# A change to a kernel

A Trainium2 kernel in Tile. Each change is traced through the code before it is run; then its result is given, and at the end why.

## The inputs

From the reference program:

~~~python
D_MODEL = 1024
BATCH = 1
SEQ = 512
DEPTH = 2
HEAD_DIM = 64
ROT_DIM = HEAD_DIM // 4
ROPE_THETA = 500000.0
Q_BLOCK = 128
EPS = 1e-6
NEG = -1e30
PLE_DIM = 256
DA_HEADS = 4
DA_QK = DA_HEADS * 2 * HEAD_DIM
DA_VDIM = 2 * HEAD_DIM
DA_WIDTH = DA_HEADS * DA_VDIM
DSA_HEADS = 8
DSA_WIDTH = DSA_HEADS * HEAD_DIM
IDX_HEADS = 8
IDX_DIM = 64
DSA_TOPK_MAX = 256
NSA_GROUPS = 2
NSA_HPG = 4
NSA_HEADS = NSA_GROUPS * NSA_HPG
NSA_WIDTH = NSA_HEADS * HEAD_DIM
KV_C = NSA_GROUPS * HEAD_DIM
CMP_LEN = 32
CMP_STRIDE = 16
CMP_HIDDEN = 128
SLC_BLOCK = 64
SLC_TOPN_MAX = 16
WINDOW = 512
FORCE_SCORE = 1e4
BRANCH_WIDTH = 512
N_BRANCH = 3
IN_SPLITS = (
    DA_QK, DA_QK, DA_WIDTH, BRANCH_WIDTH,
    DSA_WIDTH, HEAD_DIM, HEAD_DIM, BRANCH_WIDTH,
    IDX_HEADS * IDX_DIM, IDX_DIM, IDX_HEADS,
    NSA_WIDTH, KV_C, KV_C, KV_C, KV_C, KV_C, KV_C,
    BRANCH_WIDTH, NSA_HEADS * 3,
    N_BRANCH * D_MODEL,
)
N_IN = sum(IN_SPLITS)
kernel_name = "hybrid_diff_dsa_nsa_trunk"
def setup_inputs(seed: int = 0) -> dict:
    key = jax.random.key(seed)
    ks = jax.random.split(key, 20)
    def nrm(k, shape, scale):
        return jax.random.normal(k, shape, jnp.float32) * scale
    L, D = DEPTH, D_MODEL
    return {
        "x": nrm(ks[0], (BATCH, SEQ, D), 1.0),
        "p": nrm(ks[1], (DEPTH, BATCH, SEQ, PLE_DIM), 1.0),
        "positions": jnp.broadcast_to(jnp.arange(SEQ, dtype=jnp.int32)[None, :], (BATCH, SEQ)),
        "norm_g": 1.0 + nrm(ks[2], (L, D), 0.02),
        "w_in": nrm(ks[3], (L, D, N_IN), D ** -0.5),
        "diff_lambda": nrm(ks[4], (L, 4, HEAD_DIM), 0.1),
        "diff_subln_g": 1.0 + nrm(ks[5], (L, DA_VDIM), 0.02),
        "cmp_pe_k": nrm(ks[6], (L, CMP_LEN, HEAD_DIM), 0.1),
        "cmp_w1_k": nrm(ks[7], (L, CMP_LEN, HEAD_DIM, CMP_HIDDEN), (CMP_LEN * HEAD_DIM) ** -0.5),
        "cmp_w2_k": nrm(ks[8], (L, CMP_HIDDEN, HEAD_DIM), CMP_HIDDEN ** -0.5),
        "cmp_pe_v": nrm(ks[9], (L, CMP_LEN, HEAD_DIM), 0.1),
        "cmp_w1_v": nrm(ks[10], (L, CMP_LEN, HEAD_DIM, CMP_HIDDEN), (CMP_LEN * HEAD_DIM) ** -0.5),
        "cmp_w2_v": nrm(ks[11], (L, CMP_HIDDEN, HEAD_DIM), CMP_HIDDEN ** -0.5),
        "w_up": nrm(ks[12], (L, N_BRANCH, BRANCH_WIDTH, D), BRANCH_WIDTH ** -0.5),
        "w_out": nrm(ks[13], (L, D, D), D ** -0.5),
        "ple_norm_g": 1.0 + nrm(ks[14], (L, D), 0.02),
        "w_ple": nrm(ks[15], (L, PLE_DIM, D), PLE_DIM ** -0.5),
        "w_ple_gate": nrm(ks[16], (L, D, D), D ** -0.5),
        "final_norm_g": 1.0 + nrm(ks[17], (D,), 0.02),
    }
def setup_inputs(seed=0):
    import zlib
    import numpy as np
    out = dict(_drawn_inputs(seed))
    spreads = {}
    factors = {'norm_g': 3.873,
     'diff_subln_g': 8.0,
     'cmp_pe_k': 8.0,
     'cmp_w1_k': 3.009,
     'cmp_w2_k': 2.949,
     'cmp_pe_v': 5.053,
     'ple_norm_g': 117.28,
     'final_norm_g': 23.841}
    for name, (base, spread) in spreads.items():
        noise = np.random.default_rng([zlib.crc32(name.encode()), seed]).standard_normal(out[name].shape)
        drawn = base * np.exp(spread * noise) if base else spread * noise
        out[name] = __import__('jax').numpy.asarray(drawn.astype(out[name].dtype))
    for name, factor in factors.items():
        out[name] = (out[name] * factor).astype(out[name].dtype)
    return out
~~~

## The kernel

This version passes the check below. Parts that the changes do not touch are left out, as marked.

~~~python
import itertools
import math
import numpy as np
import concourse.bacc as bacc
import concourse.bass as bass
import concourse.tile as tile
from concourse import mybir
from concourse._compat import with_exitstack
from concourse.bass_utils import run_bass_kernel_spmd
F32 = mybir.dt.float32
F32R = mybir.dt.float32r
I32 = mybir.dt.int32
AF = mybir.ActivationFunctionType
ALU = mybir.AluOpType
AX = mybir.AxisListType
L, D, S, P = 2, 1024, 512, 128
KT, NQ = D // P, S // P
EPS = 1e-6
NEG = -1e30
USED = -3e38
NCMP, CW = 31, 32
ROUNDS = 16
NQB = 6
PV_LAG = 3
POOL_OUT = (2, 5)
A_TOPK = (0, 0, 1, 1)
C_TOPK = (0, 0, 1, 1)
NRAW = 4
NWS = 4
NKB = 10
THETA = 500000.0
SPLITS = (
# ... lines 33 to 38 left out
OFF = {}
# ... lines 40 to 43 left out
def _cols(name, lo=0, n=None):
    o, w = OFF[name]
    return np.arange(o + lo, o + lo + (w - lo if n is None else n))
CPERM = np.concatenate([np.arange((g * 4 + t) * 64, (g * 4 + t) * 64 + 64) for t in range(4) for g in range(2)])
# ... lines 48 to 67 left out
FT = _feature_tiles()
UNIT = {k: i for i, k in enumerate(FT)}
# ... lines 70 to 77 left out
NU = len(UNIT)
TOKC = np.concatenate([_cols("i_w"), _cols("c_bg"), _cols("b_v"), _cols("c_vs"), _cols("c_vw")])
NTOK = len(TOKC)
SM = {}
# ... lines 82 to 86 left out
NSM = _o
CO = {}
# ... lines 89 to 92 left out
NCO = _o
SWAP = list(range(8, 16)) + list(range(8)) + list(range(16, 32))
def _parts(value, widths):
    out, rest = [], value
    for bits in widths:
        e = math.floor(math.log2(abs(rest)))
        q = 2.0 ** (e - bits + 1)
        part = math.floor(rest / q) * q
        out.append(float(part))
        rest -= part
    out.append(float(np.float32(rest)))
    return out
class View:
    __slots__ = ("tile", "steps", "cells")
    def __init__(self, tile, steps, cells):
        self.tile, self.steps, self.cells = tile, steps, cells
    @property
    def shape(self):
        return self.cells.shape
    def __getitem__(self, key):
        return View(self.tile, self.steps + (("getitem", key, None),), self.cells[key])
    def rearrange(self, pattern, **sizes):
        return View(self.tile, self.steps + (("rearrange", pattern, sizes),),
                    _rearranged(self.cells, pattern, sizes))
    def bitcast(self, dt):
        return View(self.tile, self.steps + (("bitcast", dt, None),), self.cells)
    def to_broadcast(self, shape):
        return View(self.tile, self.steps + (("broadcast", shape, None),), np.broadcast_to(self.cells, shape))
    def box(self):
        a, b = int(self.cells[(0,) * self.cells.ndim]), int(self.cells[(-1,) * self.cells.ndim])
        w = self.tile.width
        return a // w, b // w, a % w, b % w
    def columns(self):
        n = 1
        for c in self.cells.shape[1:]:
            n *= c
        return n
    def put_down(self):
        x = self.tile.put_down()
        for kind, a, b in self.steps:
            if kind == "getitem":
                x = x[a]
            elif kind == "rearrange":
                x = x.rearrange(a, **b)
            elif kind == "bitcast":
                x = x.bitcast(a)
            else:
                x = x.to_broadcast(a)
        return x
# ... lines 142 to 175 left out
_CELLS = {}
class Plan:
    class Tile:
        __slots__ = ("pool", "shape", "dt", "name", "ring", "uses", "end", "slot", "real", "width",
                     "writes", "reads", "space", "users", "filler")
        def put_down(self):
            if self.real is None:
                if self.space == "dram":
                    self.real = self.pool.tile(list(self.shape), self.dt, name=self.name)
                else:
                    self.real = self.pool.tile(list(self.shape), self.dt, tag="%s%d" % (self.ring, self.slot),
                                               name=self.name, bufs=1)
            return self.real
    class Op:
        __slots__ = ("engines", "call", "args", "kw", "ins", "outs", "us", "after", "left", "next",
                     "ready", "rank", "tiles", "start", "lag", "engine", "seq")
    class Engine:
        def __init__(self, plan, names):
            self.plan, self.names = plan, names
        def __getattr__(self, call):
            return lambda *args, **kw: self.plan.add(self.names, call, args, kw)
    def __init__(self, tc):
        self.nc, self.tc = tc.nc, tc
        self.ops, self.rings, self.size = [], {}, {}
        self.shift = 0
        self.sine = None
    def engine(self, *names):
        return Plan.Engine(self, names)
    def tile(self, pool, shape, dt, name, ring, bufs, space="sbuf"):
# ... lines 205 to 216 left out
        return View(t, (), _CELLS[t.shape])
    def add(self, names, call, args, kw):
        op = Plan.Op()
        op.engines, op.call, op.args, op.kw = names, call, args, kw
# ... lines 221 to 225 left out
        op.outs = [x for x in outs if isinstance(x, View)]
        op.ins = [x for x in list(args[1:]) + list(kw.values())
                  if isinstance(x, View) and not any(x is o for o in outs[1:])]
        op.seq = len(self.ops)
        op.rank = op.seq + self.shift
        op.next, op.ready, op.start = [], 0.0, None
        op.after = set()
        op.us, op.lag = self.cost(names[0], op)
        for x in op.ins:
            box = x.box()
            for b, w in x.tile.writes:
                if self.meet(b, box):
                    op.after.add(w)
        for x in op.outs:
            box, t = x.box(), x.tile
            for line in (t.writes, t.reads):
                for b, w in line:
                    if self.meet(b, box):
                        op.after.add(w)
        for x in op.ins:
            x.tile.reads.append((x.box(), op))
        for x in op.outs:
            box, t = x.box(), x.tile
            t.writes = [(b, w) for b, w in t.writes if not self.within(b, box)] + [(box, op)]
            t.reads = [(b, w) for b, w in t.reads if not self.within(b, box) or w is op]
        func = next((a for a in args if isinstance(a, AF)), None)
        if func == AF.Sin:
            self.sine = op
        elif func in (AF.Exp, AF.Tanh) and self.sine is not None:
            op.after.add(self.sine)
        if names[0] == "tensor":
            t = op.outs[0].tile
            if t.filler is not None:
                op.after.add(t.filler)
            t.filler = op
        op.after.discard(op)
        op.tiles = {id(x.tile): x.tile for x in op.ins + op.outs}
        op.left = len(op.after)
        for t in op.tiles.values():
            t.uses += 1
            if t.space != "dram":
                t.users.append(op)
                op.left += 1
        for a in op.after:
            a.next.append(op)
        self.ops.append(op)
        return op
    @staticmethod
    def meet(a, b):
        return a[0] <= b[1] and b[0] <= a[1] and a[2] <= b[3] and b[2] <= a[3]
    @staticmethod
    def within(a, b):
        return b[0] <= a[0] and a[1] <= b[1] and b[2] <= a[2] and a[3] <= b[3]
    def cost(self, engine, op):
        if op.call == "dma_start":
            return 0.65, 2.4
        n = max(x.columns() for x in op.ins + op.outs)
        psum = any(x.tile.space == "psum" for x in op.ins + op.outs)
        if engine == "tensor":
            if op.call == "transpose":
                return 0.109, 0.25
            n = op.outs[0].columns()
            if op.ins[0].tile.dt == F32R:
                return max(0.112, 0.0135 + 0.000418 * n), 0.25
            return 2 * max(0.112, 0.0135 + n / 1200.0), 0.25
        if engine == "vector":
            us = 0.15 + n / 960.0
            if n >= 128 and not psum and len(op.ins) > 1:
                us *= 1.25
            if op.call == "tensor_tensor_reduce":
                us += 0.08
            if op.call == "match_replace":
                us += 0.08
            return us, 0.08
        if engine == "scalar":
            if op.call == "copy":
                us = 0.16 + 0.00084 * n + (0.0 if psum else 0.03)
            else:
                us = 0.30 + 0.00080 * n
            if op.kw.get("accum_out") is not None:
                us += 0.19
            return us, 0.08
        if op.call == "tensor_tensor":
            return 0.08 + 0.00248 * n, 0.08
        return 0.1 + 0.00115 * n, 0.08
    def put_down(self):
        names = ("tensor", "vector", "scalar", "gpsimd", "sync")
        free = dict.fromkeys(names, 0.0)
        can = {e: [] for e in names}
        slots = {r: [(0.0, k) for k in range(self.size[r])] for r in self.rings}
        line = {r: list(t) for r, t in self.rings.items()}
        def enter(op):
            if op.left == 0:
                for e in op.engines:
                    can[e].append(op)
        def give(ring):
            while line[ring] and slots[ring]:
                t = line[ring].pop(0)
                at, t.slot = min(slots[ring])
                slots[ring].remove((at, t.slot))
                for op in t.users:
                    op.ready = max(op.ready, at)
                    op.left -= 1
                    enter(op)
        for r in line:
            give(r)
        done = 0
        while done < len(self.ops):
            best = None
            for e in names:
                pick = None
                for op in can[e]:
                    at = max(free[e], op.ready)
                    if pick is None or (at, op.rank) < (pick[0], pick[1].rank):
                        pick = (at, op)
                if pick and (best is None or pick[0] < best[0]):
                    best = (pick[0], e, pick[1])
            if best is None:
                raise RuntimeError("the plan is stuck")
            at, e, op = best
            us, lag = (op.us, op.lag) if e == op.engines[0] else self.cost(e, op)
            op.engine, op.start = e, at
            free[e] = at + us
            for x in op.engines:
                can[x].remove(op)
            done += 1
            end = at + us + lag
            for o in op.next:
                o.ready = max(o.ready, at + us if o.engines == (e,) and op.call != "dma_start" else end)
                o.left -= 1
                enter(o)
            for t in op.tiles.values():
                t.uses -= 1
                t.end = max(t.end, end)
                if t.uses == 0 and t.space != "dram":
                    slots[t.ring].append((t.end, t.slot))
                    give(t.ring)
        E = mybir.EngineType
        with self.tc.manual_schedule(engines={E.PE, E.DVE, E.Activation, E.Pool, E.SP}):
            for op in sorted(self.ops, key=lambda o: (o.start, o.seq)):
                real = [a.put_down() if isinstance(a, View) else a for a in op.args]
                kw = {k: a.put_down() if isinstance(a, View) else a for k, a in op.kw.items()}
                getattr(getattr(self.nc, op.engine), op.call)(*real, **kw)
@with_exitstack
def trunk_kernel(ctx, tc, xT, pT, pos, freq, W, WK, small, con, out):
    nc = tc.nc
    plan = Plan(tc)
    V, G, A, T, SY = [plan.engine(e) for e in ("vector", "gpsimd", "scalar", "tensor", "sync")]
    VG = plan.engine("gpsimd", "vector")
    PS = bass.MemoryType.PSUM
    Q_LO, ROPE_ADD, BR_LO = G, V, V
    cp = ctx.enter_context(tc.tile_pool(name="cp", bufs=1))
    lp = ctx.enter_context(tc.tile_pool(name="lp", bufs=1))
    bp = ctx.enter_context(tc.tile_pool(name="bp", bufs=8))
    wp = ctx.enter_context(tc.tile_pool(name="wp", bufs=2))
    sp = ctx.enter_context(tc.tile_pool(name="sp", bufs=4))
    pp = ctx.enter_context(tc.tile_pool(name="pp", bufs=3, space=PS))
    dp = ctx.enter_context(tc.tile_pool(name="dp", bufs=1, space=bass.MemoryType.DRAM))
    uid = [0]
    def nm(s):
        uid[0] += 1
        return "%s_%d" % (s, uid[0])
    def sb(tag, shape=(P, S), dt=F32, pool=None, bufs=None):
        bufs = bufs or {id(bp): 8, id(wp): 2}.get(id(pool), 4)
        return plan.tile(pool or sp, shape, dt, nm(tag), tag, bufs)
    def ps(tag, bufs):
        return plan.tile(pp, (P, S), F32, nm(tag), tag, bufs, "psum")
    def const(name, shape, dt=F32):
        return plan.tile(cp, shape, dt, nm(name), name, 1)
    def dram(name):
        return plan.tile(dp, (P, S), F32, nm(name), name, 1, "dram")
    def mm_ps():
        return ps("mm", 3)
    def at_ps():
        return ps("at", 5)
    sc_ps = tr_ps = pv_ps = at_ps
    def tmp(dt=F32):
        return sb("t", dt=dt, bufs=5)
    def f(t):
        return t.bitcast(F32)
    posi = const("posi", [P, NQ], I32)
    A.dma_start(posi, pos)
    inv = const("inv", [P, 8], F32)
    A.dma_start(inv, freq)
    consts = const("consts", [P, NCO], F32)
    ident = consts[:, CO["ident"][0] : CO["ident"][1]]
    mask = consts[:, CO["mask"][0] : CO["mask"][1]]
    cmask = consts[:, CO["cmask"][0] : CO["cmask"][1]]
    valid = consts[:, CO["valid"][0] : CO["valid"][1]]
    ones = const("ones", [P, P], F32)
    V.memset(ones, 1.0)
    def rsqrt(y, v, n):
        h = sb("ni", (P, n), I32, bufs=2)
        t = sb("nt", (P, n), bufs=2)
        V.tensor_scalar(h, v.bitcast(I32), 1, None, ALU.logical_shift_right)
        V.tensor_scalar(y.bitcast(I32), h, -1.0, 1597463007.0, ALU.mult, ALU.add)
        for _ in range(3):
            V.tensor_tensor(t, y, y, ALU.mult)
            V.scalar_tensor_tensor(t, t, -0.5, v, ALU.mult, ALU.mult)
            V.scalar_tensor_tensor(y, t, 1.5, y, ALU.add, ALU.mult)
    def square(sums, x):
        sq = tmp()
        A.activation(sq, x, AF.Square)
        sums["n"] = sums.get("n", 0) + 1
        if 1 < sums["n"] < KT:
            before = sums.get("acc", sums.get("last"))
            if "acc" not in sums:
                sums["acc"] = sb("g", bufs=3)
            V.tensor_tensor(sums["acc"], before, sq, ALU.add)
        sums["last"] = sq
    def rms_stats(sums):
        pst = tr_ps()
        for b in range(NQ):
            c = slice(b * P, (b + 1) * P)
            T.matmul(pst[:, b : b + 1], sums["acc"][:, c], ones[:, 0:1], start=True, stop=False)
            T.matmul(pst[:, b : b + 1], sums["last"][:, c], ones[:, 0:1], start=False, stop=True)
        ms = sb("ms", (P, NQ), bufs=2)
        V.tensor_scalar(ms, pst[:, 0:NQ], 1.0 / D, EPS, ALU.mult, ALU.add)
        rstd = sb("rstd", (P, NQ), bufs=2)
        rsqrt(rstd, ms, NQ)
        prb = tr_ps()
        dg = tmp()
        for b in range(NQ):
            V.tensor_scalar(dg[:, b * P : (b + 1) * P], ident, rstd[:, b : b + 1], None, ALU.mult)
        T.matmul(prb, ones, dg, start=True, stop=True)
        R = sb("R", bufs=1)
        A.copy(R, prb)
        return rstd, R, prb
    def load_raw(src):
        raw = sb("raw", (P, S), pool=wp, bufs=NRAW)
        SY.dma_start(raw[:, : src.shape[1]], src)
        return raw
    def weights(src, n):
        his, los = [], []
        step = S // n * n
        for c in range(0, src.shape[1], step):
            w = min(step, src.shape[1] - c)
            raw = load_raw(src[:, c : c + w])
            hi = sb("whi", (P, S), F32R, pool=wp, bufs=NWS)
            lo = sb("wlo", (P, S), F32R, pool=wp, bufs=NWS)
            A.copy(hi[:, :w], raw[:, :w])
            VG.tensor_tensor(lo[:, :w], raw[:, :w], f(hi)[:, :w], ALU.subtract)
            his += [hi[:, k : k + n] for k in range(0, w, n)]
            los += [lo[:, k : k + n] for k in range(0, w, n)]
# ... lines 470 to 473 left out
    MAGIC = 12582912.0
    PI = 3.1415925
# ... lines 476 to 479 left out
    def angles():
# ... lines 481 to 483 left out
        for period, widths in ((2 * math.pi * 4096, (7,) * 7), (2 * math.pi, (12, 12))):
# ... lines 485 to 487 left out
            for part in _parts(period, widths):
                V.scalar_tensor_tensor(ang, kk, -part, ang, ALU.mult, ALU.add)
        V.tensor_scalar(ang, ang, PI, -PI, ALU.min, ALU.max)
        A.activation(sin8, ang, AF.Sin)
        V.tensor_scalar(kk, ang, -1.0, None, ALU.mult)
        V.tensor_tensor(kk, kk, ang, ALU.max)
        V.tensor_scalar(kk, kk, -1.0, math.pi / 2, ALU.mult, ALU.add)
        A.activation(cos8, kk, AF.Sin)
# ... lines 496 to 517 left out
    sums = {}
    for l in range(L):
        sm = plan.tile(lp, (P, NSM), F32, nm("small"), "small", 1)
        A.dma_start(sm, small[l])
        def par(name, a=0, n=None):
            s0, s1 = SM[name]
            return sm[:, s0 + a : (s1 if n is None else s0 + a + n)]
        have = {}
# ... lines 526 to 540 left out
        def scaled_split(xs, gname):
            his, los = [], []
            for d in range(KT):
                hi = sb("HI", dt=F32R, pool=bp)
                lo = sb("LO", dt=F32R, pool=bp)
                g = par(gname, d, 1)
                A.activation(hi, xs[d], AF.Copy, scale=g)
                V.scalar_tensor_tensor(lo, xs[d], g, f(hi), ALU.mult, ALU.subtract)
                his.append(hi)
                los.append(lo)
            return his, los
        HI, LO = scaled_split(xs, "ng")
        if l == 0:
            angles()
        def tok_product(pieces, n, evac, banks):
            banks = [bank() for bank in banks]
            for q in range(4):
                hi, lo = weights(pieces[q], n)
                for b in range(NQ):
                    c = slice(b * P, (b + 1) * P)
                    for k in range(2):
                        kt = 2 * q + k
                        T.matmul(banks[b][:, :n], HI[kt][:, c], hi[k], start=kt == 0, stop=False)
                        T.matmul(banks[b][:, :n], LO[kt][:, c], hi[k], start=False, stop=False)
                        T.matmul(banks[b][:, :n], HI[kt][:, c], lo[k], start=False, stop=kt == KT - 1)
                        yield 3 * n / 2400.0
            for b in range(NQ):
                evac(b, banks[b])
        def statistics():
            if l == 0:
                for t in xs:
                    square(sums, t)
            rstd, R, _ = rms_stats(sums)
            if l == 0:
                Cr, Sr = rope_tables(R)
            else:
                Cr, Sr = sb("cosb", bufs=1), sb("sinb", bufs=1)
                for t, b in ((Cr, base[0]), (Sr, base[1])):
                    A.dma_start(t, b)
                    V.tensor_tensor(t, t, R, ALU.mult)
            rhalf = sb("rhalf", (P, NQ), bufs=1)
            V.tensor_scalar(rhalf, rstd, 0.5, None, ALU.mult)
            have.update(rstd=rstd, R=R, Cr=Cr, Sr=Sr, rhalf=rhalf)
        iw = sb("iw", (P, NQ, 8), bufs=1)
        gate = sb("gate", (P, NQ, 24), bufs=1)
        BV = [sb("BV%d" % b, (P, 3, 64), F32R, bufs=1) for b in range(NQ)]
        VS = [sb("VS%d" % b, (P, 4, 64), F32R, bufs=1) for b in range(NQ)]
        VW = [sb("VW%d" % b, (P, 4, 64), F32R, bufs=1) for b in range(NQ)]
        def evac_tok(b, bank):
            r, rhalf = have["rstd"][:, b : b + 1], have["rhalf"]
            V.tensor_scalar(iw[:, b, :], bank[:, 0:8], r, 8.0 ** -0.5 * 64.0 ** -0.5, ALU.mult, ALU.mult)
            A.activation(gate[:, b, :], bank[:, 8:32], AF.Tanh, scale=rhalf[:, b : b + 1])
            A.activation(BV[b][:, 0, :], bank[:, 32:96], AF.Copy, scale=r)
            V.tensor_copy(BV[b][:, 2, :], f(BV[b])[:, 0, :])
            V.scalar_tensor_tensor(BV[b][:, 1, :], bank[:, 32:96], r, f(BV[b])[:, 0, :], ALU.mult, ALU.subtract)
            for dst, c in ((VS[b], 96), (VW[b], 224)):
                src = bank[:, c : c + 128].rearrange("p (g d) -> p g d", g=2)
                A.activation(dst[:, 0:4:3, :], src, AF.Copy, scale=r)
                V.scalar_tensor_tensor(dst[:, 1:3, :], src, r, f(dst)[:, 0:4:3, :], ALU.mult, ALU.subtract)
        def product(dst, wh, wl, xh, xl):
            n = len(wh)
            for k in range(n):
                T.matmul(dst, wh[k], xh[k], start=k == 0, stop=False)
                T.matmul(dst, wh[k], xl[k], start=False, stop=False)
                T.matmul(dst, wl[k], xh[k], start=False, stop=k == n - 1)
                yield 0.65
        def proj(key, xh=None, xl=None):
            hi, lo = have.pop("w", None) or weights(W[l, UNIT[key]], P)
            p = mm_ps()
            yield from product(p, hi, lo, xh or HI, xl or LO)
            return p
        def result(gen):
            while True:
                try:
                    next(gen)
                except StopIteration as e:
                    return e.value
        def rope(p):
            z, sh = tmp(), tmp()
            V.stream_shuffle(sh, p, SWAP)
            V.tensor_tensor(z, p, Cr, ALU.mult)
            G.tensor_tensor(sh, sh, Sr, ALU.mult)
            ROPE_ADD.tensor_tensor(z, z, sh, ALU.add)
            return z
        def split(z, tag, bufs, scale=1.0, eng=V):
            hi, lo = sb(tag, dt=F32R, bufs=bufs), sb(tag, dt=F32R, bufs=bufs)
            if scale == 1.0:
                A.copy(hi, z)
                eng.tensor_tensor(lo, z, f(hi), ALU.subtract)
            else:
                A.activation(hi, z, AF.Copy, scale=scale)
                V.scalar_tensor_tensor(lo, z, scale, f(hi), ALU.mult, ALU.subtract)
            return hi, lo
        def stacks(z):
            e, o = sb("Q", dt=F32R, bufs=NQB), sb("Q", dt=F32R, bufs=NQB)
            A.copy(e[0:64], z[0:64])
            A.copy(o[64:128], z[64:128])
            Q_LO.tensor_tensor(e[64:128], z[0:64], f(e)[0:64], ALU.subtract)
            Q_LO.tensor_tensor(o[0:64], z[64:128], f(o)[64:128], ALU.subtract)
            return e, o
        def dup(z, r, scale):
            h, w = sb("K", dt=F32R, bufs=NKB), sb("K", dt=F32R, bufs=NKB)
            a, b = (slice(0, 64), slice(64, 128)) if r == 0 else (slice(64, 128), slice(0, 64))
            A.activation(h[a], z[a], AF.Copy, scale=scale)
            A.activation(h[b], z[a], AF.Copy, scale=scale)
            V.scalar_tensor_tensor(w[a], z[a], scale, f(h)[a], ALU.mult, ALU.subtract)
            G.tensor_scalar(w[b], f(w)[a], 1.0, 0.0, ALU.mult, ALU.add)
            return h, w
        def qk(dst, q, k, i):
            n = P * (i + 1)
            c = slice(i * P, (i + 1) * P)
            T.matmul(dst[:, :n], q[:, c], k[0][:, :n], start=True, stop=False)
            T.matmul(dst[:, :n], q[:, c], k[1][:, :n], start=False, stop=True)
        POFF = [0, 128, 384, 768]
        QK_US = [0.22, 0.22, 0.33, 0.44]
        TR_US = [0.44, 0.33, 0.22, 0.11]
        def causal(i):
            return mask[:, 384 - i * P : 512]
        def softmax_parts(pt, i, sc, m, st):
            n = P * (i + 1)
            blk = pt[:, POFF[i] : POFF[i] + n]
            mn = sb("mx", (P, 1), bufs=8)
            V.tensor_tensor_reduce(blk, sc[:, :n], m, 1.0, -NEG, ALU.add, ALU.min, mn)
            A.activation(blk, blk, AF.Exp, bias=mn, scale=-1.0, accum_out=st[:, i : i + 1])
        def fold(o, pvb, r):
            a, b = (slice(0, 64), slice(64, 128)) if r == 0 else (slice(64, 128), slice(0, 64))
            t = tmp()
            A.copy(t[a], pvb[b])
            V.tensor_tensor(o[a], pvb[a], t[a], ALU.add)
        def branch_tile(o):
            h, w = sb("BRh", dt=F32R, bufs=5), sb("BRl", dt=F32R, bufs=5)
            A.copy(h, o)
            BR_LO.tensor_tensor(w, o, f(h), ALU.subtract)
            return h, w
        first = [result(proj(key)) for key in (("IKBK", 0), ("IQ", 0))]
        statistics()
        rstd, R, Cr, Sr = (have[k] for k in ("rstd", "R", "Cr", "Sr"))
        lam_init = 0.8 - 0.6 * math.exp(-0.3 * l)
        lpr = sb("dg", (P, P), bufs=1)
# ... lines 680 to 688 left out
        V.tensor_scalar(sub, par("sub"), 1.0 - lam_init, None, ALU.mult)
        def silu_gate(key):
            p = yield from proj(key)
            z, th = tmp(), tmp()
            V.tensor_tensor(z, p, R, ALU.mult)
            A.activation(th, z, AF.Tanh, scale=0.5)
            g = sb("g", bufs=3)
            V.scalar_tensor_tensor(g, th, 1.0, z, ALU.add, ALU.mult)
            have[key] = g
        def stacked(key):
            p = yield from proj(key)
            have[key] = stacks(rope(p))
        def keys(key, one, two):
            p = yield from proj(key)
            z = rope(p)
            have[one] = dup(z, 0, -0.125)
            have[two] = dup(z, 1, -0.125)
        def c_query(t):
# ... lines 707 to 729 left out
            have["pc", t] = pc
        def compressed(key, pe):
            p = yield from proj((key, 0))
            kv = tmp()
            V.tensor_tensor(kv, p, R, ALU.mult)
            bl = sb("P", (P, 1280), bufs=3)
# ... lines 736 to 744 left out
            have[key, 0] = blv
        def compressed2(key, unit):
            blv = have[key, 0]
            ph = mm_ps()
# ... lines 749 to 764 left out
            V.tensor_tensor(x3[:, :n], x3[:, :n], hd[:, :n], ALU.mult)
            have[key, 1] = x3
        def compressed_k():
            hk = have["KC", 1]
            pk = mm_ps()
            T.matmul(pk[:, : 2 * NCMP], par("w2k"), hk[:, : 2 * NCMP], start=True, stop=True)
            KCb = sb("KCb", (P, 64), bufs=1)
            G.memset(KCb, 0.0)
            for g in range(2):
                rows = slice(64 * g, 64 * g + 64)
                V.tensor_copy(KCb[rows, g * CW : g * CW + NCMP], pk[rows, g * NCMP : (g + 1) * NCMP])
            have["KCb"] = KCb
            yield 0.3
        def compressed_v():
# ... lines 779 to 783 left out
            pvc = mm_ps()
            T.matmul(pvc[:, 0:64], hr.rearrange("p s n -> p (s n)"), par("w2v"), start=True, stop=True)
            VCz = sb("VCz", (P, 2, 2, 64), F32R, bufs=1)
            G.tensor_scalar(VCz.rearrange("p s a d -> p s (a d)"), ones[:, None, :].to_broadcast([P, 2, P]),
                            0.0, None, ALU.mult)
            for u in range(4):
                g, rows = u % 2, slice(CW * u, CW * u + CW)
                hi, lo = (0, 1) if g == 0 else (1, 0)
                A.copy(VCz[rows, g, hi, :], pvc[rows, 0:64])
                V.tensor_tensor(VCz[rows, g, lo, :], pvc[rows, 0:64], f(VCz)[rows, g, hi, :], ALU.subtract)
# ... lines 794 to 797 left out
        def merge(n, d):
            p = yield from proj(("M%d" % n, d))
            th = tmp()
            V.tensor_tensor(th, p, R, ALU.mult)
            A.activation(th, th, AF.Tanh, scale=0.5)
            if ("raw", d) in have:
                del have["raw", d]
                V.scalar_tensor_tensor(y[d], th, 1.0, y[d], ALU.add, ALU.mult)
            else:
                ths[n, d] = th
        def rise(n, d2):
            hi, lo = weights(W[l, UNIT["UP%d" % n, d2]], P)
            br = [have["BR%d" % n, t] for t in range(4)]
            for dd in range(2):
                d = 2 * d2 + dd
                p = mm_ps()
                yield from product(p, hi[4 * dd : 4 * dd + 4], lo[4 * dd : 4 * dd + 4],
                                   [b[0] for b in br], [b[1] for b in br])
                if d not in y:
                    y[d] = sb("X", pool=bp)
                    A.copy(y[d], p)
                    have["raw", d] = True
                else:
                    th = ths.pop((n, d))
                    V.scalar_tensor_tensor(th, th, 1.0, p, ALU.add, ALU.mult)
                    G.tensor_tensor(y[d], y[d], th, ALU.add)
        def merge_up(n, d2):
            yield from merge(n, 2 * d2)
            yield from merge(n, 2 * d2 + 1)
            yield from rise(n, d2)
        acc = sb("acc", (P, 1152), bufs=1)
        AOFF = [None, 0, 256, 640]
        def index_scores(t):
            for r in range(2):
                h = 2 * t + r
                for i in range(1, NQ):
                    n = P * (i + 1)
                    sc = sc_ps()
                    qk(sc, have["IQ", t][r], have["IK"], i)
                    rl = tmp()
                    A.activation(rl[:, :n], sc[:, :n], AF.Relu)
                    a = acc[:, AOFF[i] : AOFF[i] + n]
                    V.scalar_tensor_tensor(a, rl[:, :n], iw[:, i, h : h + 1], causal(i) if h == 0 else a,
                                           ALU.mult, ALU.subtract if h == 0 else ALU.add)
                    yield QK_US[i]
        selm = [acc[:, AOFF[i] : AOFF[i] + P * (i + 1)] for i in range(1, NQ)]
        def topk():
            for _ in range(ROUNDS):
                for a in selm:
                    m8 = sb("m8", (P, 8), bufs=3)
                    V.max(m8, a)
                    V.match_replace(a, m8, a, USED)
                    yield
            for a in selm:
                V.tensor_scalar(a, a, -2e38, -NEG, ALU.is_gt, ALU.mult)
                yield
        chain = topk()
        def background(n):
            plan.shift = 400
            for _ in range(n):
                next(chain, None)
            plan.shift = 0
        tails = []
        def finish():
            for _ in range(len(tails)):
                yield from tails.pop(0)()
        def attend_a(h):
            pts, sts = [], []
            for c in range(2):
                pt = sb("P", (P, 1280), bufs=3)
# ... lines 868 to 875 left out
                sts.append(st)
                yield from finish()
            rr, cf = sb("rr", (P, 2, NQ), bufs=2), sb("cf", (P, NQ), bufs=2)
            V.reciprocal(rr[:, 0, :], sts[0])
# ... lines 880 to 886 left out
            def weigh_a():
                po = pv_ps()
                ss = sb("ss", (P, NQ), bufs=2)
                held = []
                def put():
                    i, at = held.pop(0)
                    for j in range(i + 1):
                        T.matmul(po[:, i * P : (i + 1) * P], at[:, j * P : (j + 1) * P],
                                 AV[j][:, h * P : (h + 1) * P], start=j == 0, stop=j == i)
                    return 0.22 * (i + 1)
                for i in range(NQ):
                    n = P * (i + 1)
                    tr = tr_ps()
                    for j in range(i + 1):
                        c = POFF[i] + j * P
                        T.transpose(tr[:, j * P : (j + 1) * P], pts[0][:, c : c + P], ident)
                    at = sb("PTh", bufs=3)
                    A.copy(at[:, :n], tr[:, :n])
                    held.append((i, at))
                    yield 0.11 * (i + 1)
                    if len(held) > PV_LAG:
                        yield put()
                while held:
                    yield put()
                on = sb("o", bufs=2)
                for i in range(NQ):
                    A.activation(on[:, i * P : (i + 1) * P], po[:, i * P : (i + 1) * P], AF.Copy,
                                 scale=rr[:, 0, i : i + 1])
                    junk = sb("dg", (P, P), bufs=1)
                    A.activation(junk, on[:, i * P : (i + 1) * P], AF.Square, accum_out=ss[:, i : i + 1])
                V.tensor_scalar(ss, ss, 1.0 / P, EPS, ALU.mult, ALU.add)
                rs = sb("rs", (P, NQ), bufs=2)
                rsqrt(rs, ss, NQ)
                for i in range(NQ):
                    c = slice(i * P, (i + 1) * P)
                    A.activation(on[:, c], on[:, c], AF.Copy, scale=rs[:, i : i + 1])
                def turn():
                    tr = tr_ps()
                    for i in range(NQ):
                        c = slice(i * P, (i + 1) * P)
                        T.transpose(tr[:, c], on[:, c], ident)
                    V.scalar_tensor_tensor(on, tr, sub, have["AG", h], ALU.mult, ALU.mult)
                    have["BR0", h] = branch_tile(on)
                    yield 0.5
                tails.append(turn)
            tails.append(weigh_a)
        def softmax(q, k, masks, factor):
            pt = sb("P", (P, 1280), bufs=3)
            st = sb("st", (P, NQ), bufs=4)
            rc = sb("rc", (P, NQ), bufs=4)
            for i in range(NQ):
                sc = sc_ps()
                qk(sc, q, k, i)
                softmax_parts(pt, i, sc, masks[i], st)
                if masks is masks_c:
                    background(C_TOPK[i])
                yield QK_US[i]
            V.reciprocal(rc, st)
            if factor is not None:
                V.tensor_tensor(rc, rc, factor, ALU.mult)
            for i in range(NQ):
                blk = pt[:, POFF[i] : POFF[i] + P * (i + 1)]
                A.activation(blk, blk, AF.Copy, scale=rc[:, i : i + 1])
            return pt
        def weigh(pt, vt, pvb, first, last):
            held = []
            def put():
                j, c, h, w = held.pop(0)
                T.matmul(pvb[:, c], vt[j], h[:, c], start=first and j == 0, stop=False)
                T.matmul(pvb[:, c], vt[j], w[:, c], start=False, stop=last and j == NQ - 1)
                return 2 * TR_US[j]
            for j in range(NQ):
# ... lines 959 to 966 left out
                yield TR_US[j]
                if len(held) > PV_LAG:
                    yield put()
            while held:
                yield put()
        def attend(heads, gate_key, br_key):
            o = sb("o", bufs=2)
            flat = []
            for r, (maps, before) in enumerate(heads):
                box = {}
                for m, mp in enumerate(maps):
                    flat.append((r, box, mp, m == 0, m == len(maps) - 1, before))
            def weigh_one(pt, r, box, mp, first, last, before):
                if first:
                    box["pv"] = pv_ps()
                    if before is not None:
                        before(box["pv"])
                yield from weigh(pt, mp[4], box["pv"], first and before is None, last)
                if last:
                    fold(o, box["pv"], r)
            def close():
                G.tensor_tensor(o, o, have[gate_key], ALU.mult)
                have[br_key] = branch_tile(o)
            for r, box, mp, first, last, before in flat:
                pt = yield from softmax(*mp[:4])
                yield from finish()
                def tail(a=(pt, r, box, mp, first, last, before), final=(r == 1 and last)):
                    yield from weigh_one(*a)
                    if final:
                        close()
                tails.append(tail)
        gv = gate.rearrange("p i (h k) -> p i h k", k=3)
        masks_c = [causal(i) for i in range(NQ)]
        masks_b = [causal(0)] + selm
        def vtile(X, r):
            return [X[j][:, r : r + 2, :].rearrange("p a d -> p (a d)") for j in range(NQ)]
        def attend_b(t):
            heads = [([(have["BQ", t][r], have["BK"], masks_b, None, vtile(BV, r))], None) for r in range(2)]
            yield from attend(heads, ("BG", t), ("BR1", t))
        def attend_c(t):
# ... lines 1007 to 1015 left out
            for g in range(2):
                def before(pvb, g=g):
                    vz = have["VCz"][:, g].rearrange("p a d -> p (a d)")
                    T.matmul(pvb, vz, ch, start=True, stop=False)
                q = have["CQ", t][g]
                head = g * 4 + t
                heads.append(([(q, have["KS", g], masks_c, gv[:, :, head, 1], vtile(VS, 2 * g)),
                               (q, have["KW", g], masks_c, gv[:, :, head, 2], vtile(VW, 2 * g))], before))
            yield from attend(heads, ("CG", t), ("BR2", t))
        def run(*gens):
            for g in gens:
                for _ in g:
                    pass
        def weave(att, att_us, dense, dense_us):
            gens = [att, itertools.chain(*dense)]
            done, total, live = [0.0, 0.0], [att_us, dense_us], [True, True]
            while any(live):
                k = 0 if live[0] and (not live[1] or done[0] / total[0] <= done[1] / total[1]) else 1
                try:
                    done[k] += next(gens[k])
                except StopIteration:
                    live[k] = False
        U = 5.2
        z = rope(first[0])
# ... lines 1040 to 1044 left out
        AV = [sb("X", pool=bp) for _ in range(NQ)]
# ... lines 1046 to 1061 left out
        def gate_c(t):
            return silu_gate(("CG", t))
        def query_b(t):
            return stacked(("BQ", t))
        def gate_b(t):
            return silu_gate(("BG", t))
# ... lines 1068 to 1072 left out
        for _ in chain:
# ... lines 1074 to 1082 left out
        YH, YL = [], []
# ... lines 1084 to 1089 left out
        xs, sums = [], {}
# ... lines 1091 to 1097 left out
        PH, PL = [], []
# ... lines 1099 to 1113 left out
        GH, GL = scaled_split(xs, "pg")
# ... lines 1115 to 1125 left out
    _, R, prb = rms_stats(sums)
# ... lines 1127 to 1136 left out
def _tiles(m):
    k, n = m.shape
    return m.reshape(k // P, P, n // P, P).transpose(2, 1, 0, 3).reshape(n // P, P, k)
def _arrange(x, p, positions, norm_g, w_in, diff_lambda, diff_subln_g,
             cmp_pe_k, cmp_w1_k, cmp_w2_k, cmp_pe_v, cmp_w1_v, cmp_w2_v,
             w_up, w_out, ple_norm_g, w_ple, w_ple_gate, final_norm_g):
    W = np.empty((L, NU, P, 1024), np.float32)
    WK = np.empty((L, 4, P, 2 * NTOK), np.float32)
    small = np.empty((L, P, NSM), np.float32)
    for l in range(L):
        for key, c in FT.items():
# ... lines 1148 to 1171 left out
        def put(name, v):
            small[l, :, SM[name][0] : SM[name][1]] = v
# ... lines 1174 to 1184 left out
    def putc(name, v):
        con[:, CO[name][0] : CO[name][1]] = v
# ... lines 1187 to 1206 left out
def kernel(**inputs):
    arrays = _arrange(**{k: np.asarray(v) for k, v in inputs.items()})
    nc = bacc.Bacc("TRN2", target_bir_lowering=False, num_devices=1)
    aps = [nc.dram_tensor(k, v.shape, mybir.dt.from_np(v.dtype), kind="ExternalInput").ap() for k, v in arrays.items()]
    out = nc.dram_tensor("out", (KT, P, S), F32, kind="ExternalOutput").ap()
    with tile.TileContext(nc) as tc:
        trunk_kernel(tc, *aps, out)
    r = run_bass_kernel_spmd(nc, [arrays], core_ids=[0])
    o = np.asarray(r.results[0]["out"]).reshape(D, S)
    return np.ascontiguousarray(o.T).reshape(1, S, D)
~~~

## The check

Each version is built for the chip and then run in the instruction-level simulator with its race detector on. The run must end, and the outputs must be finite and agree with the reference within bounds. A version can fail by a data race, a semaphore race, a deadlock, NaN or inf, wrong values, a read of memory that it has not written, or a refusal by the build. The simulator fills memory that was never written with NaN and refuses most reads of bytes that still belong to an earlier tile. Tile gives a tile its slot at its first write; tiles of one tag take their slots in the order in which the code first writes them, while other ready work may be reordered; a deadlock over slots is found when the kernel is built.

## Change 1, to the kernel above

~~~diff
--- before.py
+++ after.py
@@ -283,31 +283,35 @@
         psum = any(x.tile.space == "psum" for x in op.ins + op.outs)
         if engine == "tensor":
             if op.call == "transpose":
-                return 0.109, 0.25
+                return 0.109, 0.21
             n = op.outs[0].columns()
             if op.ins[0].tile.dt == F32R:
-                return max(0.112, 0.0135 + 0.000418 * n), 0.25
-            return 2 * max(0.112, 0.0135 + n / 1200.0), 0.25
+                return max(0.112, 0.0135 + 0.000418 * n), 0.21
+            return 2 * max(0.112, 0.0135 + n / 1200.0), 0.21
         if engine == "vector":
             us = 0.15 + n / 960.0
-            if n >= 128 and not psum and len(op.ins) > 1:
-                us *= 1.25
-            if op.call == "tensor_tensor_reduce":
+            if n <= 64 and not psum:
+                us += 0.12
+            elif not psum and op.call == "tensor_tensor":
+                us *= 1.38
+            elif not psum and op.call == "scalar_tensor_tensor":
+                us *= 1.3
+            if op.call in ("tensor_tensor_reduce", "match_replace"):
                 us += 0.08
-            if op.call == "match_replace":
-                us += 0.08
-            return us, 0.08
+            return us, 0.06
         if engine == "scalar":
             if op.call == "copy":
                 us = 0.16 + 0.00084 * n + (0.0 if psum else 0.03)
+            elif any(isinstance(op.kw.get(k), View) for k in ("scale", "bias")):
+                us = 0.30 + 0.00080 * n
             else:
-                us = 0.30 + 0.00080 * n
+                us = 0.22 + 0.00080 * n
             if op.kw.get("accum_out") is not None:
                 us += 0.19
-            return us, 0.08
+            return us, 0.06
         if op.call == "tensor_tensor":
-            return 0.08 + 0.00248 * n, 0.08
-        return 0.1 + 0.00115 * n, 0.08
+            return 0.08 + 0.00248 * n, 0.06
+        return 0.1 + 0.00115 * n, 0.06
     def put_down(self):
         names = ("tensor", "vector", "scalar", "gpsimd", "sync")
         free = dict.fromkeys(names, 0.0)
@@ -327,6 +331,9 @@
                     op.ready = max(op.ready, at)
                     op.left -= 1
                     enter(op)
+        def finish(e, op):
+            at = max(free[e], op.ready) + self.cost(e, op)[0] + (0.8 if e == "vector" else 0.0)
+            return at + sum(o.us for o in can[e] if o.rank < op.rank and len(o.engines) == 1 and o.ready <= at)
         for r in line:
             give(r)
         done = 0
@@ -336,6 +343,10 @@
                 pick = None
                 for op in can[e]:
                     at = max(free[e], op.ready)
+                    if len(op.engines) > 1 and pick is not None and (pick[0], pick[1].rank) < (at, op.rank):
+                        continue
+                    if len(op.engines) > 1 and e != min(op.engines, key=lambda x: finish(x, op)):
+                        continue
                     if pick is None or (at, op.rank) < (pick[0], pick[1].rank):
                         pick = (at, op)
                 if pick and (best is None or pick[0] < best[0]):
@@ -372,8 +383,8 @@
     plan = Plan(tc)
     V, G, A, T, SY = [plan.engine(e) for e in ("vector", "gpsimd", "scalar", "tensor", "sync")]
     VG = plan.engine("gpsimd", "vector")
+    Q_LO, ROPE_ADD, BR_LO = G, VG, VG
     PS = bass.MemoryType.PSUM
-    Q_LO, ROPE_ADD, BR_LO = G, V, V
     cp = ctx.enter_context(tc.tile_pool(name="cp", bufs=1))
     lp = ctx.enter_context(tc.tile_pool(name="lp", bufs=1))
     bp = ctx.enter_context(tc.tile_pool(name="bp", bufs=8))
@@ -414,15 +425,8 @@
     valid = consts[:, CO["valid"][0] : CO["valid"][1]]
     ones = const("ones", [P, P], F32)
     V.memset(ones, 1.0)
-    def rsqrt(y, v, n):
-        h = sb("ni", (P, n), I32, bufs=2)
-        t = sb("nt", (P, n), bufs=2)
-        V.tensor_scalar(h, v.bitcast(I32), 1, None, ALU.logical_shift_right)
-        V.tensor_scalar(y.bitcast(I32), h, -1.0, 1597463007.0, ALU.mult, ALU.add)
-        for _ in range(3):
-            V.tensor_tensor(t, y, y, ALU.mult)
-            V.scalar_tensor_tensor(t, t, -0.5, v, ALU.mult, ALU.mult)
-            V.scalar_tensor_tensor(y, t, 1.5, y, ALU.add, ALU.mult)
+    def rsqrt(y, v):
+        G.tensor_scalar(y, v, -0.5, None, ALU.pow)
     def square(sums, x):
         sq = tmp()
         A.activation(sq, x, AF.Square)
@@ -431,7 +435,7 @@
             before = sums.get("acc", sums.get("last"))
             if "acc" not in sums:
                 sums["acc"] = sb("g", bufs=3)
-            V.tensor_tensor(sums["acc"], before, sq, ALU.add)
+            VG.tensor_tensor(sums["acc"], before, sq, ALU.add)
         sums["last"] = sq
     def rms_stats(sums):
         pst = tr_ps()
@@ -442,7 +446,7 @@
         ms = sb("ms", (P, NQ), bufs=2)
         V.tensor_scalar(ms, pst[:, 0:NQ], 1.0 / D, EPS, ALU.mult, ALU.add)
         rstd = sb("rstd", (P, NQ), bufs=2)
-        rsqrt(rstd, ms, NQ)
+        rsqrt(rstd, ms)
         prb = tr_ps()
         dg = tmp()
         for b in range(NQ):
@@ -619,7 +623,7 @@
             z, sh = tmp(), tmp()
             V.stream_shuffle(sh, p, SWAP)
             V.tensor_tensor(z, p, Cr, ALU.mult)
-            G.tensor_tensor(sh, sh, Sr, ALU.mult)
+            VG.tensor_tensor(sh, sh, Sr, ALU.mult)
             ROPE_ADD.tensor_tensor(z, z, sh, ALU.add)
             return z
         def split(z, tag, bufs, scale=1.0, eng=V):
@@ -820,7 +824,7 @@
                 else:
                     th = ths.pop((n, d))
                     V.scalar_tensor_tensor(th, th, 1.0, p, ALU.add, ALU.mult)
-                    G.tensor_tensor(y[d], y[d], th, ALU.add)
+                    VG.tensor_tensor(y[d], y[d], th, ALU.add)
         def merge_up(n, d2):
             yield from merge(n, 2 * d2)
             yield from merge(n, 2 * d2 + 1)
@@ -914,9 +918,9 @@
                                  scale=rr[:, 0, i : i + 1])
                     junk = sb("dg", (P, P), bufs=1)
                     A.activation(junk, on[:, i * P : (i + 1) * P], AF.Square, accum_out=ss[:, i : i + 1])
-                V.tensor_scalar(ss, ss, 1.0 / P, EPS, ALU.mult, ALU.add)
+                G.tensor_scalar(ss, ss, 1.0 / P, EPS, ALU.mult, ALU.add)
                 rs = sb("rs", (P, NQ), bufs=2)
-                rsqrt(rs, ss, NQ)
+                rsqrt(rs, ss)
                 for i in range(NQ):
                     c = slice(i * P, (i + 1) * P)
                     A.activation(on[:, c], on[:, c], AF.Copy, scale=rs[:, i : i + 1])
@@ -985,7 +989,7 @@
                 if last:
                     fold(o, box["pv"], r)
             def close():
-                G.tensor_tensor(o, o, have[gate_key], ALU.mult)
+                VG.tensor_tensor(o, o, have[gate_key], ALU.mult)
                 have[br_key] = branch_tile(o)
             for r, box, mp, first, last, before in flat:
                 pt = yield from softmax(*mp[:4])
~~~

### Trace

Step 1, the hunks in order.
- `cost`: lags 0.25→0.21 and 0.08→0.06, new vector and scalar estimates. Numbers only.
- `put_down`: adds a local `finish(e, op)` and two `continue` tests for ops with two engines.
- `Q_LO, ROPE_ADD, BR_LO = G, VG, VG`: moved one line up; the rope add and the branch residual may run on gpsimd.
- `rsqrt(y, v)`: one `G.tensor_scalar(y, v, -0.5, None, ALU.pow)`; rings `ni` and `nt` (2 slots each) vanish.
- `square`: the accumulator add is VG; ring `g`.
- `rms_stats`: new call form; `ms`, `rstd`.
- `rope`: the multiply by `Sr` is VG; ring `t`.
- `rise`: `y[d]` add is VG; ring `X`.
- `weigh_a`: `ss` scaling on G, new rsqrt call.
- `close`: `o` times gate is VG.

Step 2, names. `VG` is bound on the context line directly above the new `Q_LO` line, so it exists there. Both printed callers of `rsqrt` pass two arguments: `rsqrt(rstd, ms)` and `rsqrt(rs, ss)`. Whether the left-out lines call it is not visible. The planner's `finish` is local to `Plan.put_down`; the generator `finish` in `trunk_kernel` is another scope. It reads `o.us`, `o.rank`, `o.engines`, `o.ready`, all of which `add` sets.

Step 3, cost. Could the estimate fail? `op.kw.get(k)` with `isinstance(..., View)` accepts a missing key, a float or a View. For a [P,4] vector op with no PSUM, n = 4 gives 0.15+0.004+0.12. All results are positive, which is what matters below.

Step 4, can the new `continue` lines leave the planner with nothing? Take one VG op as the only entry in `can["gpsimd"]` and `can["vector"]`. On gpsimd `pick` is None, so the first test does not skip. The second compares `e` with the minimum of `finish` over the two engines. Nothing in `free`, `can` or `ready` changes between the two visits of that trip, so the minimum is the same engine both times and that engine accepts. With other ops present, an engine skips by the first test only when `pick` is already set, so `best` is set. "the plan is stuck" therefore needs both lists empty of runnable ops, as before.

Step 5, can the new order starve a ring? `give` hands out slots by `line[ring].pop(0)`, in creation order, whatever the times. An op enters when its predecessors and its slots are there; running one op never withdraws readiness from another. Thus whether all ops finish depends on the graph and ring sizes, not on costs or engine choice. The graph changes only by dropping the `ni`/`nt` ops and tiles, which removes conditions; VG ops have the same inputs, outputs and tiles. No new stuck state follows.

Step 6, emission order. Ops are emitted by `(o.start, o.seq)`. A dependent has `ready` at least `at + us` of its producer, with us positive, so it starts strictly later. A tile taking slot k gets `at` from `t.end`, which exceeds the start of every former user, since the slot returns only at `t.uses == 0`. So each first write on a tag `%s%d` is emitted after all users of the previous tile. Every wait points to an earlier instruction, and no cycle of engines can form. Semaphores come from Tile, from the emitted accesses.

Step 7, engine legality of the VG operands. Gpsimd cannot touch PSUM, as the Trainium skill's PSUM page states, so each operand needs checking.
- Rope: `z` and `sh` are `tmp()`, SBUF; `Sr` is `sinb` or the `rope_tables` result, whose allocation is left out but which the old G multiply also had to read. The PSUM reads, `stream_shuffle(sh, p, SWAP)` and `p` times `Cr`, stay on V.
- Branch: `o`, `h`, `w` are `sb` tiles. In `turn` the PSUM tile `tr` is read by V, and `on` is passed.
- Square: `before`, `sq`, `acc` are all `sb`.
- Rise: the op with `p` stays on V; the VG one has `y[d]` and `th`.
- Close: `o` and `have[gate_key]`, ring `g`, SBUF.
- rsqrt: `ms` and `ss` are SBUF; the read of `pst` remains V.
All are legal for both engines. F32R output on either engine appears with `lo` in `weights`, which already names VG.

Step 8, pow. Operands are a [P,4] fp32 tile, immediate -0.5 and no second op; the scalar-None form on gpsimd is also that of the `VCz` fill. Could the input be zero or negative? `ms` is a sum of squares /D plus 1e-6, and `ss` a sum of squares /128 plus 1e-6, both positive, so no NaN. `y` = v^-0.5, the same function that three Newton steps approached to about fp32 rounding. The Trainium skill does not say which engine takes a pow; nothing printed contradicts it on gpsimd.

Step 9, cross-core hazard on gpsimd. The skill's GPSIMD page warns that a Pool instruction reading partitions another core wrote in the preceding one can read stale data. Now `ROPE_ADD` may write `z` on gpsimd, and `Q_LO.tensor_tensor(e[64:128], z[0:64], f(e)[0:64], ...)` on gpsimd reads it across 64 partitions. Is there a wait between them? `f(e)[0:64]` comes from `A.copy(e[0:64], z[0:64])`, on scalar, which must await the rope add's completion. Q_LO then awaits that scalar copy. The second one awaits `A.copy(o[64:128], z[64:128])`. The chain gpsimd → scalar → gpsimd orders it.

Step 10, the reverse direction: Q_LO still reading `z` while a later gpsimd op refills that slot of `t`. In the printed code the first writers of `t` tiles are V (among them `z`, `sh`, `dg`) or A (among them `sq`, `rl`), which wait across engines. In `dup`, `w[a]` is written by V between the rope and `G.tensor_scalar(w[b], f(w)[a], ...)`, so that read also has a cross-engine wait.

Step 11, plain gpsimd chains: `sh*Sr` then `z+sh`, `ss` scaling then pow, `o*gate` then `w = o-h`. Each reads the partitions it writes, so no core reads what another core wrote, and the semaphores that Tile emits from the accesses order each pair. For `w`, `A.copy(h, o)` also intervenes. If V and gpsimd alternate on `acc` or `y[d]`, the dependency is cross-engine and Tile emits the wait.

Step 12, Vector quadrants. Every VG op starts both inputs at partition 0, while `Q_LO`, whose output alone starts in another quadrant than its inputs, remains on G. No new pair for the hang rule arises.

Step 13, numbers. The changed adds use the same fp32 operands on another engine. rsqrt differs by rounding, which could in principle flip a top-k tie at the selection edge, but the former version had rounding of the same size. Activation table order is still bound by `op.after.add(self.sine)`.

Step 14, weighing. No certain fault appears. The riskiest new access is gpsimd's cross-partition read of a gpsimd-written `z`, closed by `A.copy(e[0:64], z[0:64])`. The remaining doubt is acceptance of pow on gpsimd and unseen callers. The forecast is a pass.

Verdict before the run: it passes the check (chance of passing: 88 in 100).

### Result

The version was refused by the build.

~~~text
AssertionError: tensor_scalar on nc.gpsimd: op0=pow and op1=bypass must each be one of bypass, add, subtract, mult, max, min, is_equal, is_gt, is_ge, is_le, is_lt, the Pool engine's TENSOR_SCALAR op set (neuron-cc: NCC_IXCG966 "Instruction engine check failed (Pool)"; a bit-vector op pair is a Vector-engine-only form there, NCC_IBIR766). not_equal and the bit-vector ops run on nc.vector.tensor_scalar; divide, pow, mod and abs_max on neither engine's tensor_scalar
  line 1217, in kernel: trunk_kernel(tc, *aps, out)
  line 1140, in trunk_kernel: plan.put_down()
  line 379, in put_down: getattr(getattr(self.nc, op.engine), op.call)(*real, **kw)
~~~

## Trying a fix

The message refuses a tensor_scalar on nc.gpsimd with op0=pow and op1=bypass: pow is outside that engine's set, and on neither engine's tensor_scalar is it accepted. The only printed pow is the one that change 1 put into rsqrt, `G.tensor_scalar(y, v, -0.5, None, ALU.pow)`. The kernel body had already been planned, since the frame at 1140 is `plan.put_down()`, and the refusal came when line 379 emitted the op. Step 8 left this acceptance open. A repair has to give v to the power -0.5 from accepted ops. Moving the pow to V would be refused too. The bit-shift seed must run on V, so the whole Newton chain of the passing kernel returns there, behind the new two-argument call, with n taken from the shape of v.

~~~diff
--- before.py
+++ after.py
@@ -427,5 +427,13 @@
     V.memset(ones, 1.0)
     def rsqrt(y, v):
-        G.tensor_scalar(y, v, -0.5, None, ALU.pow)
+        n = v.shape[1]
+        h = sb("ni", (P, n), I32, bufs=2)
+        t = sb("nt", (P, n), bufs=2)
+        V.tensor_scalar(h, v.bitcast(I32), 1, None, ALU.logical_shift_right)
+        V.tensor_scalar(y.bitcast(I32), h, -1.0, 1597463007.0, ALU.mult, ALU.add)
+        for _ in range(3):
+            V.tensor_tensor(t, y, y, ALU.mult)
+            V.scalar_tensor_tensor(t, t, -0.5, v, ALU.mult, ALU.mult)
+            V.scalar_tensor_tensor(y, t, 1.5, y, ALU.add, ALU.mult)
     def square(sums, x):
         sq = tmp()
~~~

No pow remains in printed code, and every restored op passed on V before. Both printed callers pass [P, 4] views, so n is 4. Rings ni and nt return with two slots each, the space that the passing kernel already held. The scaling of ss stays on gpsimd with mult and add, both in the listed set, and V waits for it. What remains is a fault hidden behind the refusal, in the new gpsimd placements or the new order; the trace's ordering argument makes that unlikely. Chance of passing: 90 in 100.

The patched version passed the check.

The run confirms that no other refusal, race or wrong value stood behind the pow in this check; the patched version was not run on a chip. The patch cures the fault. It gives up the one-op rsqrt and its place on gpsimd, while the scaling of `ss` and the `VG` placements stay. "The bit-shift seed must run on V, so the whole Newton chain" returns there overstates: the shift's need for V does not by itself put the Newton steps there.

## Why change 1 failed

The rule that decides the case comes from the message: an engine's `tensor_scalar` takes only the ops of its own set, whatever the operands are. The planner only records calls, so the builder first meets the op at emission. Before the change, `rsqrt` was protected because it built the root on vector from a shift, multiplications and additions, with no pow at all.

On a chip. The build refuses this version, so no program exists and nothing reaches a chip.

The trace in hindsight. Step 8 went wrong. It closed with "nothing printed contradicts it on gpsimd", which takes the absence of a rule for acceptance. It also leaned on the `VCz` fill for the scalar-None form, but that fill passes `ALU.mult` as its only op, so it supports the form and not the op. Step 7 already had the same gap: "All are legal for both engines" tested memory only, and listed rsqrt by its SBUF operands without its op.

The printed code gave a warning: the old `rsqrt` spent a shift, a magic constant and nine Newton ops on a function that one pow would give, and no other printed line uses `ALU.pow`. Step 14 did name the acceptance of pow as a doubt, yet gave more weight to the cross-partition read of `z`, which it called the riskiest new access; the patched version left that code as it was and passed. The arithmetic of Step 8, positive inputs and the same function, was sound but beside the point.

To carry over. When a change puts an ALU op into an instruction on an engine, and no printed line of the passing kernel uses that op in that instruction on that engine, check the op itself against that engine's set for that instruction, apart from the operands' memory and dtype. On gpsimd's `tensor_scalar`, pow is refused, and by the message it is not available on vector's either.
